# A change to a kernel

A Trainium2 kernel in Tile. Each change is traced through the code before it is run; then its result is given, and at the end why.

## The inputs

From the reference program:

~~~python
D_MODEL = 1024
BATCH = 1
SEQ = 512
DEPTH = 2
N_Q_HEADS = 8
N_KV_HEADS = 2
HEAD_DIM = 64
Q_GROUP = N_Q_HEADS // N_KV_HEADS
WINDOW = 128
BLOCK = 128
ROPE_THETA = 500000.0
ROT_DIM = HEAD_DIM // 4
ATTN_WIDTH = N_Q_HEADS * HEAD_DIM
KV_WIDTH = N_KV_HEADS * HEAD_DIM
NEG_INF = -1e30
CONV_WIDTH = D_MODEL // 2
CONV_K = 3
SSM_WIDTH = D_MODEL // 2
SSM_GROUP = 16
SSM_GROUPS = SSM_WIDTH // SSM_GROUP
SSM_STATE = 64
DT_MIN = 1e-3
DT_MAX = 1e-1
N_BRANCH = 3
GATE_WIDTH = N_BRANCH * D_MODEL
FFN_HIDDEN = -(-8 * D_MODEL // (3 * 256)) * 256
NORM_EPS = 1e-6
IN_SIZES = (ATTN_WIDTH, KV_WIDTH, KV_WIDTH, CONV_WIDTH, CONV_WIDTH, CONV_WIDTH, SSM_WIDTH, GATE_WIDTH)
IN_COLS = sum(IN_SIZES)
IN_SPLITS = tuple(int(v) for v in np.cumsum(IN_SIZES)[:-1])
kernel_name = "hybrid_gated_swa_conv_s5_block"
~~~

The reference program's inputs, by name, type and shape:

~~~text
x: float32 [1, 512, 1024]
norm_mix: float32 [2, 1024]
w_in: float32 [2, 1024, 5888]
b_gate: float32 [2, 3072]
attn_sinks: float32 [2, 8]
w_attn_o: float32 [2, 512, 1024]
conv_w: float32 [2, 3, 512]
w_conv_o: float32 [2, 512, 1024]
ssm_a_re: float32 [2, 32, 64]
ssm_a_im: float32 [2, 32, 64]
ssm_b_re: float32 [2, 32, 64, 16]
ssm_b_im: float32 [2, 32, 64, 16]
ssm_c_re: float32 [2, 32, 16, 64]
ssm_c_im: float32 [2, 32, 16, 64]
ssm_d: float32 [2, 512]
ssm_log_dt: float32 [2, 32]
w_ssm_glu: float32 [2, 512, 512]
w_ssm_o: float32 [2, 512, 1024]
w_mix_o: float32 [2, 1024, 1024]
norm_ffn: float32 [2, 1024]
w_ffn_in: float32 [2, 1024, 5632]
w_ffn_out: float32 [2, 2816, 1024]
norm_final: float32 [1024]
~~~

## The kernel

This version passes the check below. Parts that the changes do not touch are left out, as marked.

~~~python
from contextlib import ExitStack
import numpy as np
import concourse.bass as bass
import concourse.tile as tile
from concourse import mybir
from concourse._compat import with_exitstack
F32 = mybir.dt.float32
F32R = mybir.dt.float32r
I32 = mybir.dt.int32
AF = mybir.ActivationFunctionType
ALU = mybir.AluOpType
PSUM = bass.MemoryType.PSUM
P = 128
D = 1024
S = 512
DEPTH = 2
KT = D // P
NH = 8
NKV = 2
HD = 64
NB = S // P
ROT = 16
HALF = ROT // 2
THETA = 500000.0
CW = 512
GRP = 16
NSTATE = 64
TJ = 8
NCK = S // TJ
# ... lines 30 to 35 stand in the diff
V_FIN = DEPTH * V_LEN
V_ALL = V_FIN + 8
@with_exitstack
def hybrid_kernel(ctx, tc, xin, wst, vec, ssp, ssb, cst, out):
    nc = tc.nc
    V, A, T = nc.vector, nc.scalar, nc.tensor
    cp = ctx.enter_context(tc.tile_pool(name="cp", bufs=1))
    wp = ctx.enter_context(tc.tile_pool(name="wp", bufs=3))
    up = ctx.enter_context(tc.tile_pool(name="up", bufs=1))
    ap = ctx.enter_context(tc.tile_pool(name="ap", bufs=1))
# ... lines 46 to 79 stand in the diff
        T.matmul(o, wh, xl, start=False, stop=False)
        T.matmul(o, wl, xh, start=False, stop=stop)
    def gemm(o, w, kcols, xs):
        n = len(xs)
        for k in range(n):
            c = kcols(k)
            mm3(o, (w[0][:, c], w[1][:, c]), xs[k], k == 0, k == n - 1)
    def split(src, scale, shape=(P, S), hi=None, lo=None):
        if hi is None:
            hi, lo = u2(list(shape), F32R, "hi"), u2(list(shape), F32R, "lo")
        if scale is None:
            A.copy(hi, src)
            V.tensor_tensor(out=lo, in0=src, in1=hi.bitcast(F32), op=ALU.subtract)
        else:
            A.activation(hi, src, AF.Copy, scale=scale)
            V.scalar_tensor_tensor(
                out=lo, in0=src, scalar=scale, in1=hi.bitcast(F32), op0=ALU.mult, op1=ALU.subtract
            )
        return hi, lo
    def norm_accumulate(x, k, ssum):
        sq = u2([P, S], F32, "sq")
        A.activation(sq, x, AF.Square)
        if k == 0:
# ... lines 103 to 109 stand in the diff
        ms = small([P, NB], "n_ms")
        V.tensor_scalar(out=ms, in0=pm, scalar1=1.0 / D, scalar2=EPS, op0=ALU.mult, op1=ALU.add)
        hs = small([P, NB], "n_hs")
        V.tensor_scalar(out=hs, in0=ms, scalar1=-0.5, scalar2=None, op0=ALU.mult)
        half = small([P, NB], "n_half", I32)
        V.tensor_scalar(out=half, in0=ms.bitcast(I32), scalar1=1, scalar2=None, op0=ALU.logical_shift_right)
        y0 = small([P, NB], "n_y0", I32)
        V.tensor_scalar(out=y0, in0=half, scalar1=-1.0, scalar2=float(0x5F3759DF), op0=ALU.mult, op1=ALU.add)
        y = y0.bitcast(F32)
        for it in range(4):
            t = small([P, NB], f"n_t{it}")
            V.tensor_tensor(out=t, in0=y, in1=y, op=ALU.mult)
            V.tensor_tensor(out=t, in0=t, in1=hs, op=ALU.mult)
            yn = small([P, NB], f"n_y{it + 1}")
            V.scalar_tensor_tensor(out=yn, in0=t, scalar=1.5, in1=y, op0=ALU.add, op1=ALU.mult)
            y = yn
# ... lines 126 to 131 stand in the diff
        A.copy(rb, pr)
        r2 = None
# ... lines 134 to 167 stand in the diff
        else:
            V.tensor_scalar(out=out, in0=in0, scalar1=s1, scalar2=s2, op0=o0, op1=o1)
        return out
    def tt(out, a, b, op):
        V.tensor_tensor(out=out, in0=a, in1=b, op=op)
        return out
# ... lines 174 to 179 stand in the diff
        ts(k, x, factor, MAGIC, ALU.mult, ALU.add)
        k2 = tmp()
        ts(k2, k, MAGIC, None, ALU.subtract)
        return k2
    def exp_of(x0):
# ... lines 185 to 199 left out
    def sincos_of(y):
        k = round_of(y, 1.0 / (2 * np.pi))
        c1 = 6.28125
        c2 = 0.0019350051879882812
# ... lines 204 to 223 left out
    def double_angle(c, s):
        s2 = stt(tiny(), s, 2.0, c, ALU.mult, ALU.mult)
        t = tt(tmp(), s, s, ALU.mult)
        c2 = ts(tiny(), t, -2.0, 1.0, ALU.mult, ALU.add)
# ... lines 228 to 232 left out
    pw = cp.tile([P, 2, 9, LQ], F32, name="pw")
# ... lines 234 to 237 left out
    for lo_, hi_, by in ((2, 3, 1), (3, 5, 2), (5, 9, 4)):
        n = hi_ - lo_
        dst = [pw[:, i, lo_:hi_] for i in range(2)]
        src = [pw[:, i, lo_ - by : hi_ - by] for i in range(2)]
        m = [pw[:, i, by : by + 1].to_broadcast([P, n, LQ]) for i in range(2)]
        t1 = sp.tile([P, 4, LQ], F32, tag="pw_t1", bufs=1, name="pw_t1")
        t2 = sp.tile([P, 4, LQ], F32, tag="pw_t2", bufs=1, name="pw_t2")
# ... lines 245 to 257 left out
    f_re, f_im = tiny(), tiny()
    t = tt(tmp(), nre, a_re, ALU.mult)
    t2 = tt(tmp(), nim, a_im, ALU.mult)
    t = tt(tmp(), t, t2, ALU.add)
    tt(f_re, t, rden, ALU.mult)
    t = tt(tmp(), nim, a_re, ALU.mult)
# ... lines 264 to 324 stand in the diff
        tt(o_re, t1, t2, ALU.subtract)
        tt(t1, a[0], b[1], ALU.mult)
        tt(t2, a[1], b[0], ALU.mult)
        if neg_im:
# ... lines 329 to 349 stand in the diff
            for q in range(4):
                T.transpose(pv[:, q], xb[i][:, q].rearrange("p j h -> p (j h)"), ident)
# ... lines 352 to 374 stand in the diff
                q, g2 = g // 2, g % 2
                T.matmul(
# ... lines 377 to 405 stand in the diff
            for g2 in range(2):
                T.matmul(py[g2][:, q], mt[:, 2 * q + g2], ut[:, 2 * q + g2], start=True, stop=False)
            for i in range(2):
                for g2 in range(2):
                    rows = slice(g2 * 64, g2 * 64 + 64)
                    T.matmul(
                        py[g2][:, q, 1:NCK], cl[i][rows, q].rearrange("p j h -> p (j h)"),
                        xs[i][rows, q, 0 : NCK - 1], start=False, stop=(i == 1),
# ... lines 414 to 453 stand in the diff
            tt(td, h2, cs, ALU.mult)
# ... lines 455 to 461 stand in the diff
        qt = split(pq, None, shape=(P, 4, P))
        pk = auxps([P, NKV, P], "pkt")
        for j in range(NKV):
            T.transpose(pk[:, j], qkf[1][:, j * P : (j + 1) * P], ident)
        toks = slice(n * P, (n + 1) * P)
        ko = slice((n % 2) * P, (n % 2) * P + P)
# ... lines 468 to 474 stand in the diff
            for hp in range(2):
                for par in range(2):
                    rows = slice(64 * par, 64 * par + 64)
# ... lines 478 to 498 stand in the diff
                s_ = st[h // 2][:, h % 2, keys]
                A.activation(s_, s_, AF.Exp, scale=0.125, bias=nm[:, h : h + 1], accum_out=rs[:, h : h + 1])
            tt(rs, rs, es, ALU.add)
# ... lines 502 to 626 stand in the diff
            px = mmps([P, S], "px")
            gemm(px, w, lambda k: slice(k * P, (k + 1) * P), mg)
            xo = u2([P, S], F32, "xres")
            nc.sync.dma_start(xo, (xin if l == 0 else xspill)[:, m])
            tt(xo, xo, px, ALU.add)
# ... lines 632 to 638 stand in the diff
                [P, KT, S], F32, name="xspill"
            )
        xg, ssum = [], None
        for gi, (f0, f1) in enumerate(FGROUPS):
            hid = []
            for f in range(f0, f1):
# ... lines 645 to 651 stand in the diff
                tt(ub, pu, rb2, ALU.mult)
                stt(ga, th, 1.0, ga, ALU.add, ALU.mult)
                tt(ga, ga, ub, ALU.mult)
# ... lines 655 to 661 stand in the diff
                if gi == len(FGROUPS) - 1:
                    if last_layer:
                        ssum = norm_accumulate(xres[m], m, ssum)
                    else:
# ... lines 666 to 672 stand in the diff
        nc.sync.dma_start(out[:, m], y)
def _perm():
    o = np.arange(4)[:, None, None]
    h = np.arange(GRP)[None, :, None]
    g = np.arange(8)[None, None, :]
    return ((8 * o + g) * GRP + h).reshape(-1)
def _pkc(w, c0, c1):
    k = w.shape[0] // P
    return w[:, c0:c1].reshape(k, P, c1 - c0).transpose(1, 0, 2).reshape(P, -1)
def _weights(i):
    pm = _perm()
    chunks = []
    for l in range(DEPTH):
# ... lines 686 to 691 left out
        for kk in range(2):
            chunks.append(_pkc(w[kk * 512 : (kk + 1) * 512], OFF_K, OFF_K + 256))
        for m in range(4):
            for off in (OFF_CC, OFF_CX, OFF_CB):
                chunks.append(_pkc(w, off + m * P, off + (m + 1) * P))
# ... lines 697 to 709 stand in the diff
        for f0, f1 in FGROUPS:
            for f in range(f0, f1):
                chunks.append(_pkc(fi, f * P, (f + 1) * P))
                chunks.append(_pkc(fi, FFN + f * P, FFN + (f + 1) * P))
            for m in range(KT):
                chunks.append(_pkc(fo[f0 * P : f1 * P], m * P, (m + 1) * P))
    st = np.zeros((len(chunks), P, 1024), np.float32)
# ... lines 717 to 719 left out
def _layout(i):
# ... lines 721 to 724 left out
    vec = np.zeros((P, V_ALL), np.float32)
# ... lines 726 to 734 left out
    a["vec"] = vec
    ssp = np.zeros((P, 3, DEPTH * 16), np.float32)
    for n, name in enumerate(("ssm_a_re", "ssm_a_im")):
        ssp[:, n] = i[name].reshape(DEPTH, 16, 2, NSTATE).transpose(2, 3, 0, 1).reshape(P, -1)
# ... lines 739 to 749 stand in the diff
    own, before = (np.where(ok, 0.0, -8e30).astype(np.float32) for ok in (kj <= q, kj > q))
    mask = np.concatenate([own, before, own], 1)
    inv = (np.float32(THETA) ** (-np.arange(0, ROT, 2, dtype=np.float32) / np.float32(ROT))).astype(np.float32)
# ... lines 753 to 759 stand in the diff
    from concourse.bass_utils import run_bass_kernel_spmd
    arrays = _layout({k: np.asarray(v) for k, v in inputs.items()})
    nc = bacc.Bacc("TRN2", target_bir_lowering=False, num_devices=1)
    args = [
        nc.dram_tensor(n, arrays[n].shape, F32, kind="ExternalInput").ap()
        for n in ("xin", "wst", "vec", "ssp", "ssb", "cst")
# ... lines 766 to 772 stand in the diff
~~~

## The check

Each version is built for the chip and then run in the instruction-level simulator with its race detector on. The run must end, and the outputs must be finite and agree with the reference within bounds. A version can fail by a data race, a semaphore race, a deadlock, NaN or inf, wrong values, a read of memory that it has not written, or a refusal by the build. The simulator fills memory that was never written with NaN and refuses most reads of bytes that still belong to an earlier tile. Tile gives a tile its slot at its first write; tiles of one tag take their slots in the order in which the code first writes them, while other ready work may be reordered; a deadlock over slots is found when the kernel is built.

## Change 1, to the kernel above

~~~diff
--- before.py
+++ after.py
@@ -30,6 +30,8 @@
 FFN = 2816
 NFT = FFN // P
 EPS = 1e-6
+SSM_AT = [(0, 1, 13, 15, 17, 20, 29), (14, 15, 17, 19, 21, 24, 30), (18, 19, 21, 23, 25, 28, 31), (22, 23, 25, 27, 29, 32, 33)]
+ATT_AT, ATT_LAG = (0, 1, 3, 5, 7), 4
 FGROUPS = [(0, 8), (8, 16), (16, 22)]
 OFF_K, OFF_V, OFF_CB, OFF_CC, OFF_CX, OFF_U, OFF_G = 512, 640, 768, 1280, 1792, 2304, 2816
 V_NM, V_NF, V_BG, V_CW, V_SD, V_SK, V_LEN = 0, 8, 16, 40, 52, 56, 64
@@ -46,34 +48,51 @@
     sp = ctx.enter_context(tc.tile_pool(name="sp", bufs=2))
     ps = ctx.enter_context(tc.tile_pool(name="ps", bufs=1, space=PSUM))
     NU2 = 60
+    NWP, NRAW, AHEAD = 3, 2, 2
     def u2(shape, dt=F32, name="u2"):
         return up.tile(shape, dt, tag="u2", bufs=NU2, name=name)
     def mmps(shape, name):
-        return ps.tile(shape, F32, tag="mm", bufs=5, name=name)
+        return ps.tile(shape, F32, tag="mm", bufs=4, name=name)
     def auxps(shape, name):
-        return ps.tile(shape, F32, tag="aux", bufs=3, name=name)
+        return ps.tile(shape, F32, tag="aux", bufs=4, name=name)
     def small(shape, name, dt=F32, bufs=2):
         return sp.tile(shape, dt, tag=name, bufs=bufs, name=name)
     vecs = cp.tile([P, V_ALL], F32, name="vecs")
-    nc.sync.dma_start(vecs, vec)
-    csts = cp.tile([P, 4 * P + NB * ROT], F32, name="csts")
-    nc.sync.dma_start(csts, cst)
+    nc.scalar.dma_start(vecs, vec)
+    csts = cp.tile([P, 4 * P + NB * ROT + GRP], F32, name="csts")
     mask = csts[:, 0 : 3 * P]
     ident = csts[:, 3 * P : 4 * P]
-    rope = csts[:, 4 * P :].rearrange("p (n two e) -> p n two e", n=NB, two=2)
+    rope = csts[:, 4 * P : 4 * P + NB * ROT].rearrange("p (n two e) -> p n two e", n=NB, two=2)
+    same_h = csts[:, 4 * P + NB * ROT :]
     ones = cp.tile([P, P], F32, name="ones")
     nc.gpsimd.memset(ones, 1.0)
-    wnext = [0]
-    def chunk(n=1024):
-        i = wnext[0]
-        wnext[0] += 1
-        raw = wp.tile([P, 1024], F32, tag="raw", bufs=3, name="raw")
-        nc.sync.dma_start(raw[:, :n], wst[i, :, :n])
-        hi = wp.tile([P, 1024], F32R, tag="whi", bufs=3, name="whi")
+    sizes = []
+    for l in range(DEPTH):
+        sizes += [1024] * 22
+        for b in range(3):
+            sizes += [1024] * KT + [S] * 12 if b == 2 else [1024] * 2 + [S, 1024] * 6 + [S] * 2
+        sizes += [1024] * KT
+        for f0, f1 in FGROUPS:
+            sizes += [1024] * (2 * (f1 - f0)) + [(f1 - f0) * P] * KT
+    ready = []
+    loaded = [0]
+    def load_chunk(queue=nc.sync):
+        i = loaded[0]
+        if i == len(sizes):
+            return
+        loaded[0] += 1
+        n = sizes[i]
+        raw = wp.tile([P, 1024], F32, tag="raw", bufs=NRAW, name="raw")
+        queue.dma_start(raw[:, :n], wst[i, :, :n])
+        hi = wp.tile([P, 1024], F32R, tag="whi", bufs=NWP, name="whi")
+        lo = wp.tile([P, 1024], F32R, tag="wlo", bufs=NWP, name="wlo")
         A.copy(hi[:, :n], raw[:, :n])
-        lo = wp.tile([P, 1024], F32R, tag="wlo", bufs=3, name="wlo")
         V.tensor_tensor(out=lo[:, :n], in0=raw[:, :n], in1=hi[:, :n].bitcast(F32), op=ALU.subtract)
-        return hi, lo
+        ready.append((hi, lo))
+    def chunk():
+        while len(ready) <= AHEAD and loaded[0] < len(sizes):
+            load_chunk()
+        return ready.pop(0)
     def mm3(o, w, x, start, stop):
         (wh, wl), (xh, xl) = w, x
         T.matmul(o, wh, xh, start=start, stop=False)
@@ -103,7 +122,7 @@
             return sq
         V.tensor_tensor(out=ssum, in0=ssum, in1=sq, op=ALU.add)
         return ssum
-    def norm_scale(ssum, want_r2):
+    def norm_steps(ssum, want_r2, got):
         pm = auxps([P, NB], "pm")
         for i in range(NB):
             T.matmul(pm[:, i : i + 1], ssum[:, i * P : (i + 1) * P], ones[:, 0:1], start=True, stop=True)
@@ -126,6 +145,7 @@
         dg = u2([P, NB, P], F32, "dg")
         for i in range(NB):
             V.tensor_scalar(out=dg[:, i], in0=ident, scalar1=y[:, i : i + 1], scalar2=None, op0=ALU.mult)
+        yield
         pr = auxps([P, S], "pr")
         T.matmul(pr, ones, dg.rearrange("p n q -> p (n q)"), start=True, stop=True)
         rb = ap.tile([P, S], F32, tag="rb", bufs=2, name="rb")
@@ -134,34 +154,10 @@
         if want_r2:
             r2 = ap.tile([P, S], F32, tag="r2", bufs=1, name="r2")
             V.tensor_tensor(out=r2, in0=rb, in1=rb, op=ALU.mult)
-        return y, rb, r2
+        got += [y, rb, r2]
+        yield
     def vcol(l, base, i):
         return vecs[:, l * V_LEN + base + i : l * V_LEN + base + i + 1]
-    xg, ssum = [], None
-    xtiles = []
-    for k in range(KT):
-        x = u2([P, S], F32, "x")
-        nc.sync.dma_start(x, xin[:, k])
-        xg.append(split(x, vcol(0, V_NM, k)))
-        ssum = norm_accumulate(x, k, ssum)
-    rcol, rb, r2 = norm_scale(ssum, True)
-    NQ = 16
-    LQ = DEPTH * NQ
-    sspt = cp.tile([P, 3, LQ], F32, name="sspt")
-    nc.sync.dma_start(sspt, ssp)
-    ssbt = cp.tile([P, 4, DEPTH, NQ, GRP], F32, name="ssbt")
-    nc.sync.dma_start(ssbt, ssb)
-    hb = cp.tile([P, DEPTH, 24], F32, name="hb")
-    for l in range(DEPTH):
-        V.tensor_scalar(
-            out=hb[:, l], in0=vecs[:, l * V_LEN + V_BG : l * V_LEN + V_BG + 24], scalar1=0.5, scalar2=None, op0=ALU.mult
-        )
-    _n = [0]
-    def tiny(dt=F32, shape=(P, LQ)):
-        _n[0] += 1
-        return cp.tile(list(shape), dt, name=f"ssm_c{_n[0]}")
-    def tmp(dt=F32, shape=(P, LQ)):
-        return sp.tile(list(shape), dt, tag="ssm_tmp", bufs=8, name="ssm_tmp")
     def ts(out, in0, s1, s2, o0, o1=None):
         if s2 is None:
             V.tensor_scalar(out=out, in0=in0, scalar1=s1, scalar2=None, op0=o0)
@@ -174,6 +170,43 @@
     def stt(out, a, s, b, o0, o1):
         V.scalar_tensor_tensor(out=out, in0=a, scalar=s, in1=b, op0=o0, op1=o1)
         return out
+    KC = lambda k: slice(k * P, (k + 1) * P)
+    load_chunk(nc.scalar)
+    xt = [u2([P, S], F32, "x") for _ in range(KT)]
+    for k in range(KT):
+        nc.sync.dma_start(xt[k], xin[:, k])
+    xg = [split(xt[k], vcol(0, V_NM, k)) for k in range(KT)]
+    nc.sync.dma_start(csts, cst)
+    def u_products(ssum):
+        pus, got = [], []
+        norm = norm_steps(ssum, True, got)
+        for o in range(4):
+            w = chunk()
+            pu = mmps([P, S], "pu")
+            gemm(pu, w, KC, xg)
+            pus.append(pu)
+            if o >= 2:
+                next(norm)
+        return pus, got
+    ssum = None
+    for k in range(KT):
+        ssum = norm_accumulate(xt[k], k, ssum)
+    pus, rs_ = u_products(ssum)
+    NQ = 16
+    LQ = DEPTH * NQ
+    sspt = cp.tile([P, 3, LQ], F32, name="sspt")
+    nc.scalar.dma_start(sspt, ssp)
+    hb = cp.tile([P, DEPTH, 24], F32, name="hb")
+    sink8 = cp.tile([P, DEPTH, NH], F32, name="sink8")
+    for l in range(DEPTH):
+        ts(sink8[:, l], vecs[:, l * V_LEN + V_SK : l * V_LEN + V_SK + NH], 8.0, None, ALU.mult)
+        ts(hb[:, l], vecs[:, l * V_LEN + V_BG : l * V_LEN + V_BG + 24], 0.5, None, ALU.mult)
+    _n = [0]
+    def tiny(dt=F32, shape=(P, LQ)):
+        _n[0] += 1
+        return cp.tile(list(shape), dt, name=f"ssm_c{_n[0]}")
+    def tmp(dt=F32, shape=(P, LQ)):
+        return sp.tile(list(shape), dt, tag="ssm_tmp", bufs=8, name="ssm_tmp")
     MAGIC = 12582912.0
     def round_of(x, factor):
         k = tmp()
@@ -264,61 +297,19 @@
     t2 = tt(tmp(), nre, a_im, ALU.mult)
     t = tt(tmp(), t, t2, ALU.subtract)
     tt(f_im, t, rden, ALU.mult)
-    bb = [cp.tile([P, LQ, GRP], F32, name=f"bb{i}") for i in range(2)]
-    b_in = [ssbt[:, i].rearrange("p l q h -> p (l q) h") for i in range(2)]
-    c_in = [ssbt[:, 2 + i].rearrange("p l q h -> p (l q) h") for i in range(2)]
-    fb = [f.unsqueeze(2).to_broadcast([P, LQ, GRP]) for f in (f_re, f_im)]
-    bt = [u2([P, LQ, GRP], F32, "bt") for _ in range(2)]
-    tt(bt[0], b_in[0], fb[0], ALU.mult)
-    tt(bt[1], b_in[1], fb[1], ALU.mult)
-    tt(bb[0], bt[0], bt[1], ALU.subtract)
-    bt = [u2([P, LQ, GRP], F32, "bt") for _ in range(2)]
-    tt(bt[0], b_in[1], fb[0], ALU.mult)
-    tt(bt[1], b_in[0], fb[1], ALU.mult)
-    tt(bb[1], bt[0], bt[1], ALU.add)
     cph, sph = c1_, s1_
     r8 = er
     for _ in range(3):
         cph, sph = double_angle(cph, sph)
         r8 = tt(tiny(), r8, r8, ALU.mult)
-    bd = [cp.tile([P, 4, P], F32, name=f"bd{i}") for i in range(2)]
-    for b in bd:
-        nc.gpsimd.memset(b, 0.0)
+    bd = [cp.tile([P, 4 * 130], F32, name=f"bd{i}") for i in range(2)]
+    for b_ in bd:
+        nc.gpsimd.memset(b_, 0.0)
     kpad = cp.tile([P, 15 * GRP], F32, name="kpad")
     nc.gpsimd.memset(kpad[:, 0 : 7 * GRP], 0.0)
     vhl = [cp.tile([P, 2, NKV, 3 * HD], F32R, name=f"v{i}") for i in range(2)]
     for v in vhl:
         nc.gpsimd.memset(v.bitcast(F32), 0.0)
-    def ssm_tables(l):
-        tab = [[u2([P, 8, NCK], F32, "tab") for _ in range(2)] for _ in range(2)]
-        for half in range(2):
-            qs = slice(l * NQ + half * 8, l * NQ + half * 8 + 8)
-            tc_, tn_ = tab[half]
-            V.memset(tc_[:, :, 0:1], 1.0)
-            V.memset(tn_[:, :, 0:1], 0.0)
-            c, s = cph[:, qs], sph[:, qs]
-            n = 1
-            while n < NCK:
-                t1 = u2([P, 8, NCK], F32, "tabt")
-                t2 = u2([P, 8, NCK], F32, "tabt")
-                cb = c.unsqueeze(2).to_broadcast([P, 8, n])
-                sb = s.unsqueeze(2).to_broadcast([P, 8, n])
-                tt(t1[:, :, :n], tc_[:, :, :n], cb, ALU.mult)
-                tt(t2[:, :, :n], tn_[:, :, :n], sb, ALU.mult)
-                tt(tc_[:, :, n : 2 * n], t1[:, :, :n], t2[:, :, :n], ALU.subtract)
-                tt(t1[:, :, :n], tc_[:, :, :n], sb, ALU.mult)
-                tt(t2[:, :, :n], tn_[:, :, :n], cb, ALU.mult)
-                tt(tn_[:, :, n : 2 * n], t1[:, :, :n], t2[:, :, :n], ALU.add)
-                n *= 2
-                if n < NCK:
-                    s2 = small([P, 8], f"ph_s{n}", bufs=1)
-                    c2 = small([P, 8], f"ph_c{n}", bufs=1)
-                    stt(s2, s, 2.0, c, ALU.mult, ALU.mult)
-                    t = small([P, 8], "ph_t", bufs=2)
-                    tt(t, s, s, ALU.mult)
-                    ts(c2, t, -2.0, 1.0, ALU.mult, ALU.add)
-                    c, s = c2, s2
-        return tab
     def cplx(o_re, o_im, a, b, t1, t2, neg_im=False):
         tt(t1, a[0], b[0], ALU.mult)
         tt(t2, a[1], b[1], ALU.mult)
@@ -329,21 +320,77 @@
             stt(o_im, t1, -1.0, t2, ALU.mult, ALU.subtract)
         else:
             tt(o_im, t1, t2, ALU.add)
-    def ssm_octet(l, o, uperm, ut, tab, ysd):
+    def pair(name, n=2):
+        t = u2([P, n, 4, NCK], F32, name)
+        return [t[:, i] for i in range(n)]
+    def ssm_tables(l, store):
+        qs = slice(l * NQ, (l + 1) * NQ)
+        b_c = cp.tile([P, 4, NQ, GRP], F32, tag="b_c", name="b_c")
+        nc.gpsimd.dma_start(b_c, ssb[:, l])
+        bb = cp.tile([P, 2, NQ, GRP], F32, tag="bb", name="bb")
+        fb = [f[:, qs].unsqueeze(2).to_broadcast([P, NQ, GRP]) for f in (f_re, f_im)]
+        t1, t2 = [u2([P, NQ, GRP], F32, "bt") for _ in range(2)]
+        cplx(bb[:, 0], bb[:, 1], [b_c[:, 0], b_c[:, 1]], fb, t1, t2)
+        tab = cp.tile([P, 2, NQ, NCK], F32, tag="tab", name="tab")
+        store += [b_c, bb, tab]
+        yield
+        tc_, tn_ = tab[:, 0], tab[:, 1]
+        V.memset(tc_[:, :, 0:1], 1.0)
+        V.memset(tn_[:, :, 0:1], 0.0)
+        c, s = cph[:, qs], sph[:, qs]
+        n = 1
+        while n < NCK:
+            t1 = u2([P, NQ, 32], F32, "tabt")[:, :, :n]
+            t2 = u2([P, NQ, 32], F32, "tabt")[:, :, :n]
+            ang = [v.unsqueeze(2).to_broadcast([P, NQ, n]) for v in (c, s)]
+            cplx(tc_[:, :, n : 2 * n], tn_[:, :, n : 2 * n], [tc_[:, :, :n], tn_[:, :, :n]], ang, t1, t2)
+            n *= 2
+            if n < NCK:
+                s2, c2, t = small([P, NQ], "ph_s"), small([P, NQ], "ph_c"), small([P, NQ], "ph_t")
+                stt(s2, s, 2.0, c, ALU.mult, ALU.mult)
+                tt(t, s, s, ALU.mult)
+                ts(c2, t, -2.0, 1.0, ALU.mult, ALU.add)
+                c, s = c2, s2
+            if n in (16, 32):
+                yield
+        yield
+    def ssm_octet(l, o, ut, store, yso):
+        b_c, bb, tab = store
+        qs = slice(4 * o, 4 * o + 4)
         q0 = l * NQ + 4 * o
-        cl = [u2([P, 4, TJ, GRP], F32, "cl") for _ in range(2)]
-        t1 = u2([P, 4, TJ, GRP], F32, "clt")
-        t2 = u2([P, 4, TJ, GRP], F32, "clt")
-        xb = [u2([P, 4, TJ, GRP], F32, "xb") for _ in range(2)]
-        n = TJ
+        shape = [P, 4, TJ, GRP]
+        cl = [u2(shape, F32, "cl") for _ in range(2)]
+        t1, t2 = u2(shape, F32, "clt"), u2(shape, F32, "clt")
+        def powers(j0):
+            return [
+                pw[:, i, j0 : j0 + TJ, q0 : q0 + 4].rearrange("p j q -> p q j").unsqueeze(3).to_broadcast(shape)
+                for i in range(2)
+            ]
+        cplx(
+            cl[0], cl[1], [b_c[:, 2 + i, qs].unsqueeze(2).to_broadcast(shape) for i in range(2)], powers(0),
+            t1, t2, neg_im=True,
+        )
+        yield
+        xb = [u2(shape, F32, "xb") for _ in range(2)]
+        cplx(xb[0], xb[1], [bb[:, i, qs].unsqueeze(2).to_broadcast(shape) for i in range(2)], powers(1), t1, t2)
+        for i in range(2):
+            for g2 in range(2):
+                rows = slice(g2 * 64, g2 * 64 + 64)
+                dst = bd[i][rows].rearrange("p (q w) -> p q w", w=130)[:, :, 0:P]
+                A.copy(dst.rearrange("p q (h g) -> p q h g", g=8)[:, :, :, g2], bb[rows, i, qs])
+        yield
+        pk = auxps([P, P], "pk")
         for q in range(4):
-            pq = [pw[:, i, 0:n, q0 + q].unsqueeze(2).to_broadcast([P, n, GRP]) for i in range(2)]
-            cq = [c_in[i][:, q0 + q].unsqueeze(1).to_broadcast([P, n, GRP]) for i in range(2)]
-            cplx(cl[0][:, q], cl[1][:, q], cq, pq, t1[:, q], t2[:, q], neg_im=True)
-        for q in range(4):
-            pq = [pw[:, i, 1 : n + 1, q0 + q].unsqueeze(2).to_broadcast([P, n, GRP]) for i in range(2)]
-            bq = [bb[i][:, q0 + q].unsqueeze(1).to_broadcast([P, n, GRP]) for i in range(2)]
-            cplx(xb[0][:, q], xb[1][:, q], bq, pq, t1[:, q], t2[:, q])
+            for i in range(2):
+                T.matmul(
+                    pk, bd[i][:, q * P : (q + 1) * P], cl[i][:, q].rearrange("p j h -> p (j h)"),
+                    start=(q == 0 and i == 0), stop=(q == 3 and i == 1),
+                )
+        stt(kpad[:, 7 * GRP : 8 * GRP], same_h, vcol(l, V_SD, o), pk[:, 0:GRP], ALU.mult, ALU.add)
+        A.copy(kpad[:, 8 * GRP :], pk[:, GRP:])
+        mt = sp.tile([P, 8, P], F32, tag="mt", bufs=1, name="mt")
+        for jr in range(TJ):
+            nc.gpsimd.dma_start(mt[jr * GRP : (jr + 1) * GRP], kpad[:, jr * GRP : jr * GRP + P])
         vt = []
         for i in range(2):
             pv = auxps([P, 4, P], "pv")
@@ -352,23 +399,7 @@
             v = u2([P, 4, P], F32, "vt")
             A.copy(v, pv)
             vt.append(v)
-        for i in range(2):
-            for g2 in range(2):
-                rows = slice(g2 * 64, g2 * 64 + 64)
-                for q in range(4):
-                    dst = bd[i][rows, q].rearrange("p (h g) -> p h g", g=8)[:, :, 2 * q + g2]
-                    nc.any.tensor_copy(dst, bb[i][rows, q0 + q])
-        pk = auxps([P, P], "pk")
-        for q in range(4):
-            for i in range(2):
-                T.matmul(
-                    pk, bd[i][:, q], cl[i][:, q].rearrange("p j h -> p (j h)"),
-                    start=(q == 0 and i == 0), stop=(q == 3 and i == 1),
-                )
-        A.copy(kpad[:, 7 * GRP :], pk)
-        mt = sp.tile([P, 8, P], F32, tag="mt", bufs=1, name="mt")
-        for jr in range(TJ):
-            nc.gpsimd.dma_start(mt[jr * GRP : (jr + 1) * GRP], kpad[:, jr * GRP : jr * GRP + P])
+        yield
         pv = auxps([P, 2, 4, NCK], "pvv")
         for i in range(2):
             for g in range(8):
@@ -377,29 +408,23 @@
                     pv[g2 * 64 : g2 * 64 + 64, i, q], vt[i][:, q, g2 * 64 : g2 * 64 + 64], ut[:, g],
                     start=True, stop=True,
                 )
-        half, qh = o // 2, (o % 2) * 4
-        tcs = [tab[half][i][:, qh : qh + 4] for i in range(2)]
-        def s42(name):
-            t = u2([P, 2, 4, NCK], F32, name)
-            return t[:, 0], t[:, 1]
-        rt, w = s42("s_rw")
+        tcs = [tab[:, i, qs] for i in range(2)]
+        rt, w = pair("s_rw")
         A.copy(rt, r8[:, q0 : q0 + 4].unsqueeze(2).to_broadcast([P, 4, NCK]))
         V.memset(rt[:, :, 0:1], 0.0)
-        t1, t2 = s42("s_t")
-        z = s42("s_z")
-        tt(t1, pv[:, 0], tcs[0], ALU.mult)
-        tt(t2, pv[:, 1], tcs[1], ALU.mult)
-        tt(w, t1, t2, ALU.add)
+        t1, t2 = pair("s_t")
+        z = pair("s_z")
         f2 = lambda x: x.rearrange("p q c -> p (q c)")
-        V.tensor_tensor_scan(out=f2(z[0]), data0=f2(rt), data1=f2(w), initial=0.0, op0=ALU.mult, op1=ALU.add)
-        t1, t2 = s42("s_t")
-        tt(t1, pv[:, 1], tcs[0], ALU.mult)
-        tt(t2, pv[:, 0], tcs[1], ALU.mult)
-        tt(w, t1, t2, ALU.subtract)
-        V.tensor_tensor_scan(out=f2(z[1]), data0=f2(rt), data1=f2(w), initial=0.0, op0=ALU.mult, op1=ALU.add)
-        xs = s42("s_x")
-        t1, t2 = s42("s_t")
+        for i in range(2):
+            tt(t1, pv[:, i], tcs[0], ALU.mult)
+            tt(t2, pv[:, 1 - i], tcs[1], ALU.mult)
+            tt(w, t1, t2, ALU.subtract if i else ALU.add)
+            V.tensor_tensor_scan(
+                out=f2(z[i]), data0=f2(rt), data1=f2(w), initial=0.0, op0=ALU.mult, op1=ALU.add
+            )
+        xs = pair("s_x")
         cplx(xs[0], xs[1], z, tcs, t1, t2)
+        yield
         py = [auxps([P, 4, NCK], "py") for _ in range(2)]
         yj = u2([P, 8, NCK], F32, "yj")
         for q in range(4):
@@ -414,40 +439,43 @@
                     )
         for g2 in range(2):
             A.copy(yj.rearrange("p (q g2) c -> p q g2 c", g2=2)[:, :, g2], py[g2])
-        yp = u2([P, TJ, NCK], F32, "yp")
+        yd = u2([P, S], F32, "yd")
         for j in range(TJ):
-            nc.gpsimd.dma_start(yp[:, j], yj[j * GRP : (j + 1) * GRP])
-        yd = u2([P, S], F32, "yd")
-        stt(
-            yd.rearrange("p (c j) -> p j c", j=TJ), uperm, vcol(l, V_SD, o), yp, ALU.mult, ALU.add
-        )
+            nc.gpsimd.dma_start(yd[:, j * NCK : (j + 1) * NCK], yj[j * GRP : (j + 1) * GRP])
+        yield
         y2 = u2([P, S], F32, "y2")
         A.activation(y2, yd, AF.Square)
         ts(y2, y2, 0.044715, 1.0, ALU.mult, ALU.add)
         tt(y2, y2, yd, ALU.mult)
-        th = u2([P, S], F32, "th")
-        A.activation(th, y2, AF.Tanh, scale=float(np.sqrt(2.0 / np.pi)))
-        stt(ysd[o], th, 1.0, yd, ALU.add, ALU.mult)
-    def attention(l, n, qkb, kvb, kt, ot):
+        A.activation(y2, y2, AF.Tanh, scale=float(np.sqrt(2.0 / np.pi)))
+        stt(yd, y2, 1.0, yd, ALU.add, ALU.mult)
+        yield
+        yso[o] = (yd, split(yd, 0.5))
+        yield
+    def ssm_layer(l, uts, yso):
+        store = []
+        yield from ssm_tables(l, store)
+        octets = [ssm_octet(l, o, uts[o], store, yso) for o in range(4)]
+        for t in range(max(SSM_AT[3]) + 1):
+            for o in range(4):
+                if t in SSM_AT[o]:
+                    next(octets[o])
+            yield
+    def rows_of(n, pq, pkv, vs):
         qk = [u2([P, 8, HD], F32, "qr"), u2([P, 4, HD], F32, "kr")]
         r = rcol[:, n : n + 1]
-        A.activation(qk[0], qkb.rearrange("p (h d) -> p h d", d=HD), AF.Copy, scale=r)
-        kin = kvb[:, 0:P].rearrange("p (h d) -> p h d", d=HD)
+        A.activation(qk[0], pq.rearrange("p (h d) -> p h d", d=HD), AF.Copy, scale=r)
+        kin = pkv[:, 0:P].rearrange("p (h d) -> p h d", d=HD)
         for dup in range(2):
             A.activation(
                 qk[1].rearrange("p (h two) d -> p h two d", two=2)[:, :, dup], kin, AF.Copy, scale=r
             )
-        vin = kvb[:, P : 2 * P].rearrange("p (h d) -> p h d", d=HD)
-        vh, vl = vhl[0][:, n % 2, :, HD : 2 * HD], vhl[1][:, n % 2, :, HD : 2 * HD]
-        A.activation(vh, vin, AF.Copy, scale=r)
-        V.scalar_tensor_tensor(
-            out=vl, in0=vin, scalar=r, in1=vh.bitcast(F32), op0=ALU.mult, op1=ALU.subtract
-        )
+        A.activation(vs[:, n], pkv[:, P : 2 * P], AF.Copy, scale=r)
         for t_, nh in zip(qk, (8, 4)):
             cs = rope[:, n, 0].unsqueeze(1).to_broadcast([P, nh, HALF])
             sn = rope[:, n, 1].unsqueeze(1).to_broadcast([P, nh, HALF])
-            ta, tb = small([P, nh, HALF], f"ro_a{nh}", bufs=1), small([P, nh, HALF], f"ro_b{nh}", bufs=1)
-            td, te = small([P, nh, HALF], f"ro_c{nh}", bufs=1), small([P, nh, HALF], f"ro_d{nh}", bufs=1)
+            ta, tb = small([P, nh, HALF], f"ro_a{nh}"), small([P, nh, HALF], f"ro_b{nh}")
+            td, te = small([P, nh, HALF], f"ro_c{nh}"), small([P, nh, HALF], f"ro_d{nh}")
             h1, h2 = t_[:, :, 0:HALF], t_[:, :, HALF:ROT]
             tt(ta, h1, cs, ALU.mult)
             tt(tb, h2, sn, ALU.mult)
@@ -455,7 +483,8 @@
             tt(te, h1, sn, ALU.mult)
             tt(h1, ta, tb, ALU.subtract)
             tt(h2, td, te, ALU.add)
-        qkf = [t_.rearrange("p h d -> p (h d)") for t_ in qk]
+        return [t_.rearrange("p h d -> p (h d)") for t_ in qk]
+    def attention(l, n, qkf, vs, kt, ot):
         pq = auxps([P, 4, P], "pq")
         for j in range(4):
             T.transpose(pq[:, j], qkf[0][:, j * P : (j + 1) * P], ident)
@@ -468,7 +497,8 @@
         split(pk, None, hi=kt[0][:, :, ko], lo=kt[1][:, :, ko])
         keys = slice(0, P) if n == 0 else slice(0, 2 * P)
         msk = mask[:, (n % 2) * P : (n % 2) * P + 256]
-        for k in range(NKV):
+        yield
+        def scores(k):
             st = [u2([P, 2, 256], F32, "st") for _ in range(2)]
             m8 = small([P, 4], "at_m")
             pS = [auxps([P, 2, 256], "pS") for _ in range(2)]
@@ -478,21 +508,18 @@
                     w = [qt[i][rows, 2 * k + hp] for i in range(2)]
                     x = [kt[i][rows, k, keys] for i in range(2)]
                     mm3(pS[par][:, hp, keys], w, x, True, True)
-            for par in range(2):
-                tt(
-                    st[par][:, :, keys], pS[par][:, :, keys],
-                    msk[:, keys].unsqueeze(1).to_broadcast([P, 2, keys.stop]), ALU.add,
+            c = l * V_LEN + V_SK + 4 * k
+            for h in range(4):
+                V.tensor_tensor_reduce(
+                    out=st[h // 2][:, h % 2, keys], in0=pS[h // 2][:, h % 2, keys], in1=msk[:, keys], scale=1.0,
+                    scalar=sink8[:, l, 4 * k + h : 4 * k + h + 1], op0=ALU.add, op1=ALU.max,
+                    accum_out=m8[:, h : h + 1],
                 )
-                V.tensor_reduce(
-                    out=m8[:, 2 * par : 2 * par + 2], in_=st[par][:, :, keys],
-                    op=ALU.max, axis=mybir.AxisListType.X,
-                )
-            sink = vecs[:, l * V_LEN + V_SK + 4 * k : l * V_LEN + V_SK + 4 * k + 4]
+            sink = vecs[:, c : c + 4]
             nm = small([P, 4], "at_nm")
-            stt(nm, m8, 0.125, sink, ALU.mult, ALU.max)
+            ts(nm, m8, -0.125, None, ALU.mult)
             es = small([P, 4], "at_es")
-            tt(es, sink, nm, ALU.subtract)
-            ts(nm, nm, -1.0, None, ALU.mult)
+            tt(es, sink, nm, ALU.add)
             A.activation(es, es, AF.Exp)
             rs = small([P, 4], "at_rs")
             for h in range(4):
@@ -502,125 +529,172 @@
             V.reciprocal(rs, rs)
             for h in range(4):
                 s_ = st[h // 2][:, h % 2, keys]
-                ts(s_, s_, rs[:, h : h + 1], None, ALU.mult)
-            po = auxps([P, 2, P], "po")
-            first = True
+                A.activation(s_, s_, AF.Copy, scale=rs[:, h : h + 1])
+            return st
+        def turned(st):
+            pts = []
             for kb in range(1 if n == 0 else 2):
                 pT = auxps([P, 4, P], "pT")
                 for h in range(4):
                     T.transpose(pT[:, h], st[h // 2][:, h % 2, kb * P : (kb + 1) * P], ident)
-                pt = split(pT, None, shape=(P, 4, P))
+                pts.append(split(pT, None, shape=(P, 4, P)))
+            return pts
+        def values(k, pts):
+            po = auxps([P, 2, P], "po")
+            for kb, pt in enumerate(pts):
                 for par in range(2):
-                    vs = slice(HD, 3 * HD) if par == 0 else slice(0, 2 * HD)
-                    w = [vhl[i][:, kb, k, vs] for i in range(2)]
+                    c = slice(HD, 3 * HD) if par == 0 else slice(0, 2 * HD)
+                    w = [vhl[i][:, kb, k, c] for i in range(2)]
                     x = [pt[i][:, 2 * par : 2 * par + 2] for i in range(2)]
-                    last = (n == 0 or kb == 1) and par == 1
-                    mm3(po, w, x, first, last)
-                    first = False
+                    mm3(po, w, x, kb == 0 and par == 0, kb == len(pts) - 1 and par == 1)
             for j in range(2):
                 split(po[:, j], None, hi=ot[2 * k + j][0][:, toks], lo=ot[2 * k + j][1][:, toks])
+        st0 = scores(0)
+        yield
+        st1 = scores(1)
+        pt0 = turned(st0)
+        c = slice(HD, 2 * HD)
+        split(
+            vs[:, n].rearrange("p (k d) -> p k d", d=HD), None,
+            hi=vhl[0][:, n % 2, :, c], lo=vhl[1][:, n % 2, :, c],
+        )
+        yield
+        values(0, pt0)
+        pt1 = turned(st1)
+        yield
+        values(1, pt1)
+        yield
     for l in range(DEPTH):
-        uperm = []
+        if l > 0:
+            pus, rs_ = u_products(ssum)
+        rcol, rb, r2 = rs_
+        uts = []
         for o in range(4):
-            w = chunk()
-            pu = mmps([P, S], "pu")
-            gemm(pu, w, lambda k: slice(k * P, (k + 1) * P), xg)
             u = u2([P, TJ, NCK], F32, "uperm")
             tt(
-                u.rearrange("p j c -> p c j"), pu.rearrange("p (c j) -> p c j", j=TJ),
+                u.rearrange("p j c -> p c j"), pus[o].rearrange("p (c j) -> p c j", j=TJ),
                 rb.rearrange("p (c j) -> p c j", j=TJ), ALU.mult,
             )
-            uperm.append(u)
-        uts = []
-        for o in range(4):
             ut = u2([P, 8, NCK], F32, "ut")
             for jr in range(TJ):
-                nc.gpsimd.dma_start(ut[jr * GRP : (jr + 1) * GRP], uperm[o][:, TJ - 1 - jr])
+                nc.gpsimd.dma_start(ut[jr * GRP : (jr + 1) * GRP], u[:, TJ - 1 - jr])
             uts.append(ut)
+        yso = [None] * 4
+        side = [ssm_layer(l, uts, yso)]
+        def aside():
+            for g in list(side):
+                if next(g, "end") == "end":
+                    side.remove(g)
+        def run(units):
+            for _ in units:
+                aside()
         pq = [mmps([P, S], "pqb") for _ in range(NB)]
         for kk in range(4):
             w = chunk()
             for n in range(NB):
                 for k2 in range(2):
                     k = 2 * kk + k2
-                    xs = [xg[k][i][:, n * P : (n + 1) * P] for i in range(2)]
-                    wc = [w[i][:, k2 * S : (k2 + 1) * S] for i in range(2)]
-                    T.matmul(pq[n], xs[0], wc[0], start=(k == 0), stop=False)
-                    T.matmul(pq[n], xs[0], wc[1], start=False, stop=False)
-                    T.matmul(pq[n], xs[1], wc[0], start=False, stop=(k == KT - 1))
-        qsb = []
+                    mm3(
+                        pq[n], [xg[k][i][:, n * P : (n + 1) * P] for i in range(2)],
+                        [w[i][:, k2 * S : (k2 + 1) * S] for i in range(2)], k == 0, k == KT - 1,
+                    )
+            aside()
         wkv = [chunk(), chunk()]
+        vs = u2([P, NB, P], F32, "vs")
         kt = [ap.tile([P, NKV, 2 * P], F32R, tag=f"kt{i}", bufs=1, name=f"kt{i}") for i in range(2)]
         ot = [(u2([P, S], F32R, "oth"), u2([P, S], F32R, "otl")) for _ in range(4)]
+        blocks = []
         for n in range(NB):
-            pkv = mmps([P, 256], "pkv")
+            pkv = auxps([P, 256], "pkv")
             for k in range(KT):
-                xs = [xg[k][i][:, n * P : (n + 1) * P] for i in range(2)]
-                wc = [wkv[k // 4][i][:, (k % 4) * 256 : (k % 4) * 256 + 256] for i in range(2)]
-                T.matmul(pkv, xs[0], wc[0], start=(k == 0), stop=False)
-                T.matmul(pkv, xs[0], wc[1], start=False, stop=False)
-                T.matmul(pkv, xs[1], wc[0], start=False, stop=(k == KT - 1))
-            attention(l, n, pq[n], pkv, kt, ot)
+                c = slice((k % 4) * 256, (k % 4) * 256 + 256)
+                mm3(
+                    pkv, [xg[k][i][:, n * P : (n + 1) * P] for i in range(2)],
+                    [wkv[k // 4][i][:, c] for i in range(2)], k == 0, k == KT - 1,
+                )
+            blocks.append(attention(l, n, rows_of(n, pq[n], pkv, vs), vs, kt, ot))
+        def attention_layer():
+            for t in range(3 * ATT_LAG + ATT_AT[-1] + 1):
+                for n in range(NB):
+                    if t - ATT_LAG * n in ATT_AT:
+                        next(blocks[n])
+                yield
         cv = []
-        for m in range(4):
-            pc = []
-            for _ in range(3):
-                w = chunk()
-                p_ = mmps([P, S], "pc")
-                gemm(p_, w, lambda k: slice(k * P, (k + 1) * P), xg)
-                pc.append(p_)
-            z = u2([P, S], F32, "cz")
-            tt(z, pc[0], r2, ALU.mult)
-            tt(z, pc[1], z, ALU.mult)
-            y = u2([P, S], F32, "cy")
-            A.activation(y, z, AF.Copy, scale=vcol(l, V_CW, 2 * 4 + m))
-            stt(y[:, 1:], z[:, : S - 1], vcol(l, V_CW, 4 + m), y[:, 1:], ALU.mult, ALU.add)
-            stt(y[:, 2:], z[:, : S - 2], vcol(l, V_CW, m), y[:, 2:], ALU.mult, ALU.add)
-            tt(y, pc[2], y, ALU.mult)
-            tt(y, y, rb, ALU.mult)
-            cv.append(split(y, None))
+        def conv_units():
+            for m in range(4):
+                pc = []
+                for i in range(3):
+                    w = chunk()
+                    p_ = mmps([P, S], "pc")
+                    gemm(p_, w, KC, xg)
+                    pc.append(p_)
+                    if i < 2:
+                        yield
+                z = u2([P, S], F32, "cz")
+                tt(z, pc[0], r2, ALU.mult)
+                tt(z, pc[1], z, ALU.mult)
+                y = u2([P, S], F32, "cy")
+                A.activation(y, z, AF.Copy, scale=vcol(l, V_CW, 2 * 4 + m))
+                stt(y[:, 1:], z[:, : S - 1], vcol(l, V_CW, 4 + m), y[:, 1:], ALU.mult, ALU.add)
+                stt(y[:, 2:], z[:, : S - 2], vcol(l, V_CW, m), y[:, 2:], ALU.mult, ALU.add)
+                tt(y, pc[2], y, ALU.mult)
+                tt(y, y, rb, ALU.mult)
+                cv.append(split(y, None))
+                yield
         merged = [None] * KT
-        def branch(b, op, sink_fn):
+        mg = [None] * KT
+        def gate(b, m):
+            pg = mmps([P, S], "pg")
+            gemm(pg, chunk(), KC, xg)
+            g = u2([P, S], F32, "g")
+            tt(g, pg, rb, ALU.mult)
+            A.activation(g, g, AF.Tanh, scale=0.5, bias=hb[:, l, b * 8 + m : b * 8 + m + 1])
+            return g
+        def project(b, m, op, g):
+            py = mmps([P, S], "py")
+            gemm(py, chunk(), KC, op)
+            if merged[m] is None:
+                merged[m] = u2([P, S], F32, "merged")
+                stt(merged[m], g, 1.0, py, ALU.add, ALU.mult)
+                return
+            gv, pv = g, py
+            if b == 2:
+                gv = g.rearrange("p (c j) -> p c j", j=TJ)
+                pv = py.rearrange("p (j c) -> p c j", j=TJ)
+            stt(gv, gv, 1.0, pv, ALU.add, ALU.mult)
+            tt(merged[m], merged[m], g, ALU.add)
+            if b == 2:
+                mg[m] = split(merged[m], 0.5)
+        def branch_units(b, op):
+            before = None
+            for m in range(KT + 1):
+                g = gate(b, m) if m < KT else None
+                if before is not None:
+                    project(b, m - 1, op, before)
+                    yield
+                before = g
+        g2 = []
+        def gate_units():
             for m in range(KT):
-                if m % 2 == 0:
-                    wo = chunk()
-                wg = chunk()
-                pg = mmps([P, S], "pg")
-                gemm(pg, wg, lambda k: slice(k * P, (k + 1) * P), xg)
-                g = u2([P, S], F32, "g")
-                tt(g, pg, rb, ALU.mult)
-                A.activation(g, g, AF.Tanh, scale=0.5, bias=hb[:, l, b * 8 + m : b * 8 + m + 1])
-                py = mmps([P, S], "py")
-                gemm(py, wo, lambda k: slice(k * 256 + (m % 2) * P, k * 256 + (m % 2) * P + P), op)
-                if merged[m] is None:
-                    merged[m] = u2([P, S], F32, "merged")
-                    stt(merged[m], g, 1.0, py, ALU.add, ALU.mult)
-                else:
-                    stt(g, g, 1.0, py, ALU.add, ALU.mult)
-                    tt(merged[m], merged[m], g, ALU.add)
-                if sink_fn:
-                    sink_fn(m)
-        tab = ssm_tables(l)
-        branch(1, cv, None)
-        ysd = [u2([P, S], F32, "ysd") for _ in range(4)]
-        for o in range(4):
-            ssm_octet(l, o, uperm[o], uts[o], tab, ysd)
-        branch(0, ot, None)
-        yso = [split(ysd[o], 0.5) for o in range(4)]
+                g2.append(gate(2, m))
+                yield
+        side.insert(0, attention_layer())
+        run(conv_units())
+        run(branch_units(1, cv))
+        run(branch_units(0, ot))
+        run(gate_units())
+        while side:
+            aside()
         gl = []
         for m in range(4):
-            if m % 2 == 0:
-                wo = chunk()
             pz = mmps([P, S], "pz")
-            gemm(pz, wo, lambda k: slice(k * 256 + (m % 2) * P, k * 256 + (m % 2) * P + P), yso)
+            gemm(pz, chunk(), KC, [y[1] for y in yso])
             sg = u2([P, S], F32, "sg")
             A.activation(sg, pz, AF.Tanh, scale=0.5)
-            stt(sg, sg, 1.0, ysd[m], ALU.add, ALU.mult)
+            stt(sg, sg, 1.0, yso[m][0], ALU.add, ALU.mult)
             gl.append(split(sg, 0.25))
-        mg = [None] * KT
-        def sink_merge(m):
-            mg[m] = split(merged[m], 0.5)
-        branch(2, gl, sink_merge)
+        for m in range(KT):
+            project(2, m, gl, g2[m])
         xres, xg2, ssum = [], [], None
         for m in range(KT):
             w = chunk()
@@ -632,7 +706,8 @@
             xres.append(xo)
             xg2.append(split(xo, vcol(l, V_NF, m)))
             ssum = norm_accumulate(xo, m, ssum)
-        _, rb2, _ = norm_scale(ssum, False)
+        rs_ = []
+        norm2 = norm_steps(ssum, False, rs_)
         last_layer = l == DEPTH - 1
         if not last_layer:
             xspill = ctx.enter_context(tc.tile_pool(name="dr", bufs=1, space=bass.MemoryType.DRAM)).tile(
@@ -645,7 +720,10 @@
                 pg, pu = mmps([P, S], "pfg"), mmps([P, S], "pfu")
                 for p_ in (pg, pu):
                     w = chunk()
-                    gemm(p_, w, lambda k: slice(k * P, (k + 1) * P), xg2)
+                    gemm(p_, w, KC, xg2)
+                    if f == 0:
+                        next(norm2)
+                rb2 = rs_[1]
                 ga, ub, th = u2([P, S], F32, "ga"), u2([P, S], F32, "ub"), u2([P, S], F32, "th")
                 tt(ga, pg, rb2, ALU.mult)
                 A.activation(th, ga, AF.Tanh, scale=0.5)
@@ -655,7 +733,7 @@
                 hid.append(split(ga, 0.5))
             nk = f1 - f0
             for m in range(KT):
-                w = chunk(nk * P)
+                w = chunk()
                 px = mmps([P, S], "pfo")
                 gemm(px, w, lambda k: slice(k * P, (k + 1) * P), hid)
                 tt(xres[m], xres[m], px, ALU.add)
@@ -666,7 +744,10 @@
                         nc.sync.dma_start(xspill[:, m], xres[m])
                         xg.append(split(xres[m], vcol(l + 1, V_NM, m)))
                         ssum = norm_accumulate(xres[m], m, ssum)
-        rcol, rb, r2 = norm_scale(ssum, not last_layer)
+    rs_ = []
+    for _ in norm_steps(ssum, False, rs_):
+        pass
+    rb = rs_[1]
     for m in range(KT):
         y = u2([P, S], F32, "yout")
         stt(y, xres[m], vecs[:, V_FIN + m : V_FIN + m + 1], rb, ALU.mult, ALU.mult)
@@ -697,13 +778,15 @@
         wg = i["w_ssm_glu"][l][pm][:, pm]
         outs = {0: i["w_attn_o"][l], 1: i["w_conv_o"][l], 2: i["w_ssm_o"][l][pm]}
         for b in (1, 0, 2):
+            gates = [_pkc(w, OFF_G + b * D + m * P, OFF_G + b * D + (m + 1) * P) for m in range(KT)]
+            outp = [_pkc(outs[b], m * P, (m + 1) * P) for m in range(KT)]
             if b == 2:
-                for m in range(2):
-                    chunks.append(_pkc(wg, m * 256, (m + 1) * 256))
-            for m in range(KT):
-                if m % 2 == 0:
-                    chunks.append(_pkc(outs[b], m * P, (m + 2) * P))
-                chunks.append(_pkc(w, OFF_G + b * D + m * P, OFF_G + b * D + (m + 1) * P))
+                chunks += gates + [_pkc(wg, m * P, (m + 1) * P) for m in range(4)] + outp
+            else:
+                chunks.append(gates[0])
+                for m in range(KT - 1):
+                    chunks += [gates[m + 1], outp[m]]
+                chunks.append(outp[KT - 1])
         for m in range(KT):
             chunks.append(_pkc(i["w_mix_o"][l], m * P, (m + 1) * P))
         fi, fo = i["w_ffn_in"][l], i["w_ffn_out"][l]
@@ -739,11 +822,11 @@
     ld = np.repeat(i["ssm_log_dt"].reshape(DEPTH, 16, 2, 1), NSTATE, axis=3)
     ssp[:, 2] = ld.transpose(2, 3, 0, 1).reshape(P, -1)
     a["ssp"] = ssp
-    ssb = np.zeros((P, 4, DEPTH, 16, GRP), np.float32)
+    ssb = np.zeros((P, DEPTH, 4, 16, GRP), np.float32)
     for n, name in enumerate(("ssm_b_re", "ssm_b_im")):
-        ssb[:, n] = i[name].reshape(DEPTH, 16, 2, NSTATE, GRP).transpose(2, 3, 0, 1, 4).reshape(P, DEPTH, 16, GRP)
+        ssb[:, :, n] = i[name].reshape(DEPTH, 16, 2, NSTATE, GRP).transpose(2, 3, 0, 1, 4).reshape(P, DEPTH, 16, GRP)
     for n, name in enumerate(("ssm_c_re", "ssm_c_im")):
-        ssb[:, 2 + n] = i[name].reshape(DEPTH, 16, 2, GRP, NSTATE).transpose(2, 4, 0, 1, 3).reshape(P, DEPTH, 16, GRP)
+        ssb[:, :, 2 + n] = i[name].reshape(DEPTH, 16, 2, GRP, NSTATE).transpose(2, 4, 0, 1, 3).reshape(P, DEPTH, 16, GRP)
     a["ssb"] = ssb
     q = np.arange(P)[:, None]
     kj = np.arange(P)[None, :]
@@ -753,7 +836,7 @@
     ang = (np.arange(S, dtype=np.float32)[:, None] * inv[None, :]).astype(np.float64)
     rope = np.stack([np.cos(ang), np.sin(ang)], 1).astype(np.float32)
     rope = rope.reshape(NB, P, 2, HALF).transpose(1, 0, 2, 3).reshape(P, -1)
-    a["cst"] = np.concatenate([mask, np.eye(P, dtype=np.float32), rope], 1)
+    a["cst"] = np.concatenate([mask, np.eye(P, dtype=np.float32), rope, np.repeat(np.eye(GRP, dtype=np.float32), 8, 0)], 1)
     return a
 def kernel(**inputs):
     import concourse.bacc as bacc
@@ -766,7 +849,8 @@
     ]
     args.append(nc.dram_tensor("out", (P, KT, S), F32, kind="ExternalOutput").ap())
     with tile.TileContext(nc) as tc:
-        hybrid_kernel(tc, *args)
+        if True:
+            hybrid_kernel(tc, *args)
     r = run_bass_kernel_spmd(nc, [arrays], core_ids=[0])
     o = r.results[0]["out"]
     return np.ascontiguousarray(o.transpose(1, 0, 2).reshape(D, S).T)[None]
~~~

### Trace

**Step 1. Hunks in order.**
- Constants: `SSM_AT` (four rows of seven), `ATT_AT, ATT_LAG`.
- Pools: "mm" 5→4 banks, "aux" 3→4; raw 3→2; `csts` gains 16 columns (`same_h`).
- Weights: `sizes`, `ready`, `load_chunk`, prefetch with `AHEAD = 2`.
- `norm_steps` becomes a generator; `u_products` drives it.
- Prologue: `xt`, queues, `sink8`, `hb`.
- SSM: `b_c`, `bb`, `tab` per layer in `cp`; `bd` padded to 4*130; D folded into `kpad`; octets are generators with (j c) output.
- Attention: `rows_of` plus a generator; `vs` buffer; `tensor_tensor_reduce`.
- Layer body: `side`/`aside` interleave conv, branches and gates.
- FFN and final norm use the generator. Host: chunk order, `ssb` layout, `cst`.

**Step 2. Does `sizes` match the chunks?** The first 22 are u 4, q 4, kv 2, conv 12, each 1024 columns. For b=1 and 0 the host emits g0, g1, o0, g2, o1, …, g7, o6, o7. `[1024] * 2 + [S, 1024] * 6 + [S] * 2` gives the same sixteen, as a 512-row output chunk has 4*128 columns. `branch_units` consumes gate 0, gate 1, project 0, …, project 7: equal. For b=2: 8 gates, then 4 glu and 8 output chunks of 512, consumed by `gate_units`, the `pz` loop and `project(2, …)`. FFN tails of 8*128 and 6*128 agree.

**Step 3. Can prefetch jam the three weight slots?** An ordinary `chunk()` loads one chunk after the previous gemm is written. The hard place is `wkv = [chunk(), chunk()]`: two are ready (A, B); the first call loads C and pops A, the second loads D and pops B. D needs A's slot, and A's last reader, the pkv matmul of n=3, comes later in the code. Does that matmul need D? It needs A, B, `xg` and an aux bank. D alone is held, and ready work may pass it. No cycle.

**Step 4. PSUM counts.** 4+4 = 8 banks. "mm": `pus` holds four, read by the `uperm` multiply, which needs `rb`; `rb` comes from `pm` and `pr` in aux, written before the pq matmuls. `pq` then takes four, read by `rows_of`. Conv holds three `pc`. In aux, `pkv` uses one each, `pS` two, `py` two. No simultaneous need exceeds four.

**Step 5. Generator counts.** `norm_steps` yields twice; `u_products` calls it at o=2 and 3, the FFN twice at f==0, before `rb2 = rs_[1]`. `ssm_tables` yields four times, equal to the four `aside()` calls of the pq loop. `ssm_octet` yields seven, attention five; the tables list seven and five. Attention spans 20 ticks: 12 conv plus 8 of branch 1, so `ot` is full before `branch_units(0, ot)` first projects. SSM's 34 ticks end during `gate_units`.

**Step 6. Shared single buffers under interleave.** `bd` is written by octet steps 2 at ticks 1, 15, 19, 23 and read at 13, 17, 21, 25: alternating. `mt` has one buffer: octet 0 reads it in step 5 at tick 17, and octet 1 writes a new one at tick 17. The loop `for o in range(4)` runs octet 0 first, so the reader is written first. Ticks 21 and 25 repeat this. For `vhl`, block n+1 overwrites slot (n+1)%2 at tick 4n+7, where block n's `values(1, pt1)` also sits; `for n in range(NB)` puts block n earlier. `kt` is overwritten at 4n+4, after block n's last scores at 4n+3.

**Step 7. Sixty u2 slots.** After tick 14: `xg` 16, `ut` 4, `vs` 1, `ot` 8, `cv` 8, merged 3, g 1, attention 8 (pt1 4, qt 2, st0 2), octet 0's cl and vt 4, octet 1's cl and clt 4. That is 57. Then gate m=4 makes 58 and merged[3] makes 59 before g 3 is released: 58. At tick 15, `values(1, pt1)` drops four, st1 adds two, qt leaves, pt0 adds four: 58 at most. Octet 0's vt then frees two before s_rw, s_t, s_z. At tick 18, octet 2 raises the total to 56, merged[7] to 57, and `cv` leaves. Later: `xg` 16, merged 8, g2 8, yso 12 and small temporaries. The maximum is 59. It fits, narrowly.

**Step 8. `bd` indices.** Written at q*130 + 8h + g2, read as columns q*128 …, that is 8h + 2q + g2 inside block q. The largest is 390+120+1 = 511, inside 512. Gaps remain zero from the memset, since each octet writes the same places.

**Step 9. D in `kpad`.** Partitions of `pk` are 8h+g; `same_h` row p is `eye[p // 8]`. Block 7 is lag 0: jr + j - 7 = 0 with input time 7-jr. So D*u is added once, and the old `stt` with `uperm` is gone. `stt` has one PSUM input, as the Trainium skill's PSUM page demands of VectorE.

**Step 10. Token order.** `yd` is now (j c); `pz`, `sg` and `yso[m][0]` share that order. `project` with b == 2 reads py as "(j c) -> c j" and g as "(c j) -> c j". Orders agree.

**Step 11. Scores.** `tensor_tensor_reduce` adds the mask to a PSUM operand, with max starting from `sink8` = 8*sink. Then nm = -0.125*max equals the former negated max(0.125 m, sink), and es = exp(sink + nm). Head column h matches `st[h // 2][:, h % 2]`. For n=0 only 128 keys are written and `turned` reads only kb=0. The builder's body for this call is not printed; the arguments name one SBUF and one PSUM tensor and a [P,1] scalar, which the VectorE page allows.

**Step 12. Tables and space.** `cplx` on `bb` gives b_re f_re - b_im f_im and the matching sum; the tables write n:2n from :n, without overlap. ph tags keep two buffers for old and new angle. `cp` loses 8 KiB of `ssbt` and 4 KiB of `bb`, gains 4+2+8; raw returns 4 KiB. Growth is not positive overall by much; no sum is needed. `ssb[:, l]` matches the new host layout. `ident` is loaded before `u_products`; `ts`, `tt`, `stt` are defined before use.

**Step 13. Weighing.** No fault was found. The riskiest new accesses are the `mt` reuse at tick 17, closed by `for o in range(4)`, and u2 at 59 of 60. The remaining doubt is the builder's acceptance of `tensor_tensor_reduce` with a per-partition scalar, and the D prefetch. The forecast is that the version will pass.

Verdict before the run: it passes the check (chance of passing: 77 in 100).

### Result

The version passed the check.

## Why change 1 passed

A near version read memory that it had not written, or went out of bounds:

~~~text
RuntimeError: Attempt to read data for sbuf tensor oth_806 (id: 223) accessed memory that's potentially conflicting with
  - cy_1146 (line 53, id: 285)
~~~

From that version to this one:

~~~diff
--- before.py
+++ after.py
@@ -32,5 +32,5 @@
 EPS = 1e-6
 SSM_AT = [(0, 1, 13, 15, 17, 20, 29), (14, 15, 17, 19, 21, 24, 30), (18, 19, 21, 23, 25, 28, 31), (22, 23, 25, 27, 29, 32, 33)]
-ATT_AT, ATT_LAG = (0, 2, 4, 6, 8), 4
+ATT_AT, ATT_LAG = (0, 1, 3, 5, 7), 4
 FGROUPS = [(0, 8), (8, 16), (16, 22)]
 OFF_K, OFF_V, OFF_CB, OFF_CC, OFF_CX, OFF_U, OFF_G = 512, 640, 768, 1280, 1792, 2304, 2816
~~~

The tightest place is the completion of `ot` before `branch_units(0, ot)` first reads it. `run` calls `aside()` once per yield. `conv_units` yields 12 times and `branch_units(1, cv)` 8 times, so attention gets 20 ticks, 0 to 19. The generator runs `3 * ATT_LAG + ATT_AT[-1] + 1` ticks. With `ATT_AT, ATT_LAG = (0, 1, 3, 5, 7), 4` that is 12 + 7 + 1 = 20, and block 3's `values(1, pt1)` falls on tick 19, the last one available, with no slack.

In the near version the last entry is 8, so 21 ticks are needed and block 3's `values(1, pt1)` falls on tick 20. The first yield of `branch_units(0, ot)` comes after `project(0, 0, …)`, so that gemm is written earlier. It reads `ot[2]` while the last 128 token columns have no write in the code yet. The slot came from the shared "u2" tag, and those bytes still belonged to a released `cy`. That matches the read of `oth_806` conflicting with `cy_1146`; that the tile is `ot[2]` is likely, as the message gives no index. Tile makes a read wait for writes that stand earlier in the code, not for one written later in the code. The deciding rule comes from the code's own counts, and the check's rule refuses the stale bytes.

On a chip. No chip run of this version is shown, and a pass in the simulator leaves that open.

The trace in hindsight. The forecast was right. Step 5 decided it: "Attention spans 20 ticks: 12 conv plus 8 of branch 1" is the exact equality that the near version breaks by one. Step 13 named the `mt` reuse and the u2 count as riskiest instead and did not mark this zero margin. Recounted, the seven and five yields, the `mt` and `vhl` ticks, the u2 peak of 59 and the `bd` maximum of 511 all hold. Step 11 assumed the unprinted `tensor_tensor_reduce` seeds its max from the scalar. The prefetch doubt of steps 3 and 13 is settled for the build and the simulator.

To carry over. When a producer is spread over generator ticks beside other work, count the ticks it needs against the yields that occur before the first consumer is written in the code; here 20 against 20 passes and 21 reads unwritten columns.
